# A change to a kernel

A Trainium2 kernel in raw Bass. Each change is traced through the code before it is run; then its result is given, and at the end why.

## The inputs

From the reference program:

~~~python
D_MODEL = 1024
BATCH = 1
SEQ = 512
DEPTH = 2
GRID_W = 64
CTX_LEN = 256
EPS = 1e-6
POOL_WINDOWS = (2, 4, 8, 16)
POOL_GROUPS = len(POOL_WINDOWS)
POOL_GROUP_DIM = D_MODEL // 8
POOL_WIDTH = POOL_GROUPS * POOL_GROUP_DIM
SGU_HEADS = 4
SGU_HEAD_DIM = D_MODEL // 8
SGU_WIDTH = SGU_HEADS * SGU_HEAD_DIM
CHUNK = 128
AB_IN = 2 * POOL_WIDTH + 3 * SGU_WIDTH
AB_MIX = POOL_WIDTH + SGU_WIDTH
FNET_HEADS = 4
FNET_HEAD_DIM = D_MODEL // 8
FNET_WIDTH = FNET_HEADS * FNET_HEAD_DIM
MLA_HEADS = 8
QK_NOPE = 64
QK_ROPE = 32
V_DIM = 64
Q_LORA = D_MODEL // 4
KV_LORA = D_MODEL // 8
MLA_WIDTH = MLA_HEADS * V_DIM
CD_IN = 2 * FNET_WIDTH + Q_LORA + KV_LORA + QK_ROPE + MLA_WIDTH
CD_MIX = FNET_WIDTH + MLA_WIDTH
ROPE_AXIS = QK_ROPE // 2
ROPE_BASE = 10000.0
Q_BLOCK = 128
ALPHA = (2 * DEPTH) ** 0.25
BETA = (8 * DEPTH) ** -0.25
N_EVEN = (DEPTH + 1) // 2
N_ODD = DEPTH // 2
DEPTH_2 = 1
MEM_LEN = 256
NEG_INF = -1e30
CONV_WIDTH = 512
CONV_KERNEL = 31
NSA_HEADS = 8
def setup_inputs(seed=0):
    out = dict(first_inputs(seed))
    for name, value in second_inputs(seed + 1).items():
        if name != "x":
            out[name + "_2"] = value
    return out
def setup_inputs(seed=0):
    import zlib
    import numpy as np
    out = dict(_drawn_inputs(seed))
    spreads = {}
    factors = {'ctx': 8.0,
     'c_ctx': 8.0,
     'ab_b_mod': 8.0,
     'ab_pool_scale': 8.0,
     'ab_sgu_b': 8.0,
     'ab_ln_b': 5.016,
     'cd_b_mod': 8.0,
     'cd_q_norm': 8.0,
     'cd_kv_norm': 8.0,
     'cd_w_q_up': 8.0,
     'cd_w_kv_up': 4.739,
     'cd_ln_b': 4.885,
     'mix_norm_g_2': 6.101,
     'conv_dw_b_2': 3.562,
     'conv_ln_g_2': 6.211,
     'conv_ln_b_2': 7.481,
     'cmp_pos_2': 8.0,
     'cmp_b1_2': 8.0,
     'cmp_b2_2': 8.0,
     'mem_q_norm_g_2': 8.0,
     'mem_kv_norm_g_2': 8.0,
     'peer_norm_g_2': 8.0,
     'peer_w_q_2': 4.14,
     'peer_sub_keys_2': 4.157,
     'peer_u_2': 4.603,
     'peer_v_2': 4.144,
     'final_norm_g_2': 2.823}
    for name, (base, spread) in spreads.items():
        noise = np.random.default_rng([zlib.crc32(name.encode()), seed]).standard_normal(out[name].shape)
        drawn = base * np.exp(spread * noise) if base else spread * noise
        out[name] = __import__('jax').numpy.asarray(drawn.astype(out[name].dtype))
    for name, factor in factors.items():
        out[name] = (out[name] * factor).astype(out[name].dtype)
    return out
~~~

## The kernel

This version passes the check below. Parts that the changes do not touch are left out, as marked.

~~~python
import numpy as np
import concourse.bass as bass
from concourse import mybir
from contextlib import ExitStack
D, L, LC, P = 1024, 512, 256, 128
T = L + LC
KC = D // P
EPS = 1e-6
ALPHA = 4 ** 0.25
NEG = -1e30
SEGS = [(0, L), (L, LC)]
POOL_WINDOWS = (2, 4, 8, 16)
HEADS, QK, DV = 8, 96, 64
N_CMP = 31
# ... lines 15 to 36 left out
TILE_LAST = [max(n for n in range(ITEMS) if ITEM_TILE[n] == t) for t in range(4)]
# ... lines 38 to 40 left out
    out, done = {}, 0
# ... lines 42 to 59 left out
class Jobs:
# ... lines 61 to 63 left out
    def take(self, bank):
        self.uses[bank] += 1
        return bank, self.uses[bank]
# ... lines 67 to 76 left out
def build(nc, a, out):
# ... lines 78 to 84 left out
    with ctx:
        def sem(name):
            return ctx.enter_context(nc.semaphore(name))
# ... lines 88 to 90 left out
        rows = ctx.enter_context(nc.sbuf_tensor("rows", [1, 64], fp32))
        ident = ctx.enter_context(nc.sbuf_tensor("ident", [P, P], fp32))
        ones = ctx.enter_context(nc.sbuf_tensor("ones", [P, P], fp32))
        small = ctx.enter_context(nc.sbuf_tensor("small", [P, 976], fp32))
        psum = ctx.enter_context(nc.psum_tensor("psum", [P, 8 * 512], fp32))
        def area(kb, *shape, dt=None):
            n = int(np.prod(shape))
            v = arena[:, int(kb * KB):int(kb * KB) + n]
            if dt is not None:
                v = v.bitcast(dt)
            if len(shape) == 2:
                v = v.rearrange("p (a b) -> p a b", b=shape[1])
            elif len(shape) == 3:
                v = v.rearrange("p (a b c) -> p a b c", b=shape[1], c=shape[2])
            elif len(shape) == 4:
                v = v.rearrange("p (a b c d) -> p a b c d", b=shape[1], c=shape[2], d=shape[3])
            return v
        vcol, at = {}, 0
# ... lines 109 to 111 left out
        def vc(name, i=0, n=1):
            return vec[:, vcol[name] + i:vcol[name] + i + n]
        scol = [0]
        def sm(n):
            scol[0] += n
            assert scol[0] <= 976
            return small[:, scol[0] - n:scol[0]]
# ... lines 119 to 166 left out
        QN = area(96, 4, L)
        QR = area(104, 4, L)
        KC2 = area(112, 2, 2, L)
        KS = area(120, L)
        KW = area(122, L)
        VSW = area(124, 4, 256)
        CMPW1 = area(128, 2, 16, P)
        UC = area(144, 4, L + TAPS - 1)
        CA = area(153, 4, L)
        CACC = area(161, 4, L)
        OATT = area(169, 4, L)
# ... lines 178 to 180 left out
        MASK = area(153, L)
        SM = area(88, 4, L)
        CMASK = area(181.5, 4, 32)
        RMAT = area(182, P)
        CMPW2 = area(182.5, 2, 64)
        CPOS = area(183, 2, 16)
        HD = area(183.25, 2, 64)
# ... lines 188 to 194 stand in the diff
        SB2 = area(169, 4, L)
        SQ2 = area(144, 4, L)
        TMP2 = area(156, 2, L)
        ANG = area(190, L)
        ANK = area(192, L)
        POSI = area(188, L, dt=i32)
        MEMT = X[:, :, L:T]
        MEMSQ = area(108, KC, LC)
        MK = area(32, KC, LC)
        MV = area(40, 2, D)
        MQ = area(96, 2, KC, HL)
        MO = MQ
        MP = area(160, 2, 2, LC)
        MPT = area(164, 2, 2, HL)
        RSM = area(192, LC)
# ... lines 210 to 246 left out
        sgu_tmp = sm(24)
        mx = sm(8)
        nmx = sm(8)
        rsum = sm(8)
        rinv = sm(8)
# ... lines 252 to 259 stand in the diff
        best = sm(16)
        nbest = sm(1)
        pos = sm(16).bitcast(u32)
        pa = sm(16).bitcast(u32)
        pb = sm(16).bitcast(u32)
# ... lines 265 to 279 left out
        last_rstd = sm(1)
        bank_full = [sem(f"bank_full{b}") for b in range(8)]
        bank_free = [sem(f"bank_free{b}") for b in range(8)]
        w_full = [sem(f"w_full{s}") for s in range(RING)]
        names = """w_used small_loaded inputs_loaded const_ready dve_step cond_ready mod_ab_ready mod_cd_ready
            h1_dve h1_act x_scaled sgu_stats sgu_var sgu_sqrt vn_ready ug_ready ab_const_loaded residual
            centered squared rstd_ready scaled norm_ready h_ready fft_const_loaded mla_const_loaded
            lora_sq lora_ready k_rope_ready p_max p_ready pt_used nsa_const_loaded pos_loaded angles cos_sin rooted
            uc_ready conv_pad conv_tap conv_y cmp_exp cmp_ready cmp_pt_used mix_conv
            mem_loaded mem_sq mem_ready subk_loaded fin_loaded idx_ready select_step topk_max topk_exp u_dotted
            gelu_done wgt_ready diag_ready y_full y_free fin_sq fin_sqrt fin_ready
            out_stored pq_full pq_used mem_o_used xb_ready chunks_summed last_sum last_sq last_root last_gain sgu_biased ug_biased row_used p_exp cmp_shifted mask_loaded""".split()
        S = {n: sem(n) for n in names}
        row_full = [sem(f"row_full{i}") for i in range(len(ROW_KB))]
        def bank(j, n=512, lo=0, p0=0, p1=P):
            return psum[p0:p1, j[0] * 512 + lo:j[0] * 512 + lo + n]
        def claim(pe, j):
            if j[1] > 1:
                pe.wait_ge(bank_free[j[0]], j[1] - 1)
        def done(ins, j):
            ins.then_inc(bank_full[j[0]], 1)
        def full(eng, j):
            eng.wait_ge(bank_full[j[0]], j[1])
        def freed(ins, j):
            ins.then_inc(bank_free[j[0]], 1)
        def read_out(eng, jobs):
            last = {}
            for b, n in jobs:
                last[b] = max(n, last.get(b, 0))
            for b, n in last.items():
                eng.wait_ge(bank_free[b], n)
        J = Jobs()
# ... lines 312 to 346 left out
        N1 = 32
        j_s1 = [None] * N1
        j_pt1 = [None] * N1
        j_o1 = [None] * 4
        for i in range(N1):
            j_s1[i] = J.take(2 * (i % 2))
            j_pt1[i] = J.take(4)
            if i % 8 == 0:
                j_o1[i // 8] = J.take(6 + (i // 8) % 2)
# ... lines 356 to 358 left out
        j_mk = J.turn(1)
        j_pos = J.turn(1)
        j_ln_cd = [mean_cd, J.turn(1)]
        j_mk += J.turn(1)
        j_pos += J.turn(1)
        j_rms_mix = J.turn(1)
        j_mk += J.turn(2)
# ... lines 366 to 369 left out
        j_v2 = J.turn(2)
        j_qr2 = J.turn(4)
        j_kr2 = J.turn(2)
        j_v2 += J.turn(2)
        j_hid = J.turn(2)
# ... lines 375 to 396 stand in the diff
        j_mv += [J.take(2)]
        J.align()
        j_rms_mq = J.turn(1)
        j_out2 = J.turn(8, [j_rms_mq[0][0]])
        j_mv += J.turn(2)
        j_mq = J.turn(8)
        j_s3 = [[J.take(h % 2) for h in range(4)]]
        j_pt3 = [[J.take(2 + h % 2) for h in range(4)]]
        j_o3 = [[J.take(4 + h) for h in range(4)]]
# ... lines 406 to 408 left out
        j_tx = [[J.take(k) for k in (0, 1, 2, 3)]]
        j_pq = [J.take(4)]
        j_th = [[J.take(k) for k in (5, 6, 7, 0)]]
        j_sc = [J.take(1)]
        j_pq.append(J.take(4))
        j_sc.append(J.take(2))
        j_y = [[J.take(2 * (t % 2)), J.take(2 * (t % 2) + 1)] for t in range(4)]
        for hp in range(2, HEADS2):
            j_pq.append(J.take(4))
            j_sc.append(J.take(4))
        j_s3.append([J.take(5) for _ in range(4)])
        j_pt3.append([J.take(6) for _ in range(4)])
        j_o3.append([J.take(7) for _ in range(4)])
        j_mo.append([J.take(5 + c % 2) for c in range(8)])
        j_rms_pe.append(J.take(7))
        j_tx.append([J.take(k) for k in (5, 6, 5, 6)])
        j_th.append([J.take(k) for k in (7, 5, 6, 7)])
        first_block, at = {}, 0
        for name, n in BLOCKS:
            first_block[name] = at
            at += n
        block = ctx.enter_context(nc.Block())
        @block.sync
        def _(sp):
            sp.dma_start(vec[:, :], a["vec"]).then_inc(S["small_loaded"], 16)
            sp.dma_start(rows[:, :], a["rows"]).then_inc(S["small_loaded"], 16)
            sp.dma_start(ident[:, :], a["ident"]).then_inc(S["small_loaded"], 16)
# ... lines 436 to 460 left out
        def _(pe):
# ... lines 462 to 538 left out
            for g in range(4):
                for s, (tiles, first) in enumerate(((4, 0), (2, 4))):
                    j = j_pool[2 * g + s]
                    claim(pe, j)
                    for t in range(tiles):
                        src = [q for q in (t - 1, t, t + 1) if 0 <= q < tiles]
# ... lines 545 to 649 left out
            def scores1(i):
                h, qt = 2 * (i // 8) + i % 2, i // 2 % 4
# ... lines 652 to 658 left out
            def transpose1(i):
                j = j_pt1[i]
                claim(pe, j)
                pe.wait_ge(S["p_ready"], i + 1)
# ... lines 663 to 665 left out
            def values1(i):
                hp, qt = i // 8, i // 2 % 4
                jo = j_o1[hp]
# ... lines 669 to 671 left out
                for kt in range(6):
                    for half in range(2):
# ... lines 674 to 676 left out
                        if kt == 5 and half == 0:
                            ins.then_inc(S["pt_used"], 1)
                if qt == 3:
                    done(ins, jo)
                    pe.wait_ge(bank_full[jo[0]], jo[1])
                    pe.sem_inc(S["pt_used"], 1)
                else:
                    ins.then_inc(S["pt_used"], 1)
# ... lines 685 to 696 left out
            def memory_keys(c, first, last):
                w = weights(("mem_k_lo", "mem_k_hi")[c // 4], 0)
                j = j_mk[c]
                for k in range(first, last):
# ... lines 701 to 703 left out
                    ins = mm(bank(j, LC), w[:, c % 4, k, :], MEMT[:, k, :], start=(k == 0), stop=(k == KC - 1))
                if last == KC:
# ... lines 706 to 729 left out
            for t in range(4):
                if t == 2:
                    read_out(pe, j_q2 + j_k2)
                    for c in range(4):
                        claim(pe, j_qr2[c])
                        done(mm(bank(j_qr2[c]), RMAT[:, :], QN[:, c, :], start=True, stop=True), j_qr2[c])
                    for c, src in enumerate((KS, KW)):
                        claim(pe, j_kr2[c])
                        done(mm(bank(j_kr2[c]), RMAT[:, :], src[:, :], start=True, stop=True), j_kr2[c])
# ... lines 739 to 744 left out
            for kv in range(2):
                j = j_hid[kv]
                claim(pe, j)
                for lp in range(16):
                    src = KC2[:, kv, :, 2 * lp:2 * lp + 16 * (N_CMP - 1) + 1:16]
                    ins = mm(bank(j, 2 * N_CMP), CMPW1[:, kv, lp, :], src, start=(lp == 0), stop=(lp == 15))
                done(ins, j)
            read_out(pe, j_hid)
            claim(pe, j_kct[0])
            for g in range(2):
                ins = mm(bank(j_kct[0], N_CMP, p0=64 * g, p1=64 * g + 64), CMPW2[:, 0, :], HD[:, 0, N_CMP * g:N_CMP * (g + 1)],
                         start=True, stop=True)
# ... lines 757 to 800 stand in the diff
                claim(pe, j)
                pe.wait_ge(S["p_ready"], N1 + i + 1)
# ... lines 803 to 817 stand in the diff
                else:
                    ins.then_inc(S["pt_used"], 1)
            def memory_values(b, t, first, last):
                w = weights(("mem_v_lo", "mem_v_hi")[b], 0)
                j = j_mv[2 * b + t]
                for k in range(first, last):
# ... lines 824 to 826 left out
                if last == KC:
# ... lines 828 to 830 left out
            def memory_step(i):
                if 8 <= i < 24:
                    n = i + 8
                    memory_keys(n // 4, 2 * (n % 4), 2 * (n % 4) + 2)
                elif 24 <= i < 32:
                    memory_values(0, 0, i - 24, i - 23)
# ... lines 837 to 865 stand in the diff
            chunk_sum(j_rms_mq[0], SUM2[:, :], L, 32)
            for t in range(2):
                memory_values(1, t, 0, KC)
            pe.wait_ge(S["h_ready"], 32)
# ... lines 870 to 874 left out
            read_out(pe, j_mk + j_mv + j_mq)
            def scores3(s, h):
                j = j_s3[s][h]
                claim(pe, j)
                for qt in range(2):
                    for c in range(2):
                        ins = mm(bank(j, LC, LC * qt), MQ[:, s, 2 * h + c, qt * P:(qt + 1) * P], MK[:, 2 * h + c, :],
                                 start=(c == 0), stop=(c == 1))
                done(ins, j)
            def transpose3(s, h):
                j = j_pt3[s][h]
                claim(pe, j)
                pe.wait_ge(S["p_ready"], N1 + 64 + 2 * (4 * s + h + 1))
                for kt in range(2):
                    for qt in range(2):
                        ins = nc.tensor.transpose(bank(j, P, kt * HL + qt * P), MP[:, h % 2, qt, kt * P:(kt + 1) * P], ident[:, :])
                done(ins, j)
            def values3(s, h):
# ... lines 893 to 895 left out
                for c in range(2):
                    for kt in range(2):
                        ins = mm(bank(j, HL, HL * c), MV[:, kt, h * 256 + c * P:h * 256 + (c + 1) * P], MPT[:, h % 2, kt, :],
                                 start=(kt == 0), stop=(kt == 1))
# ... lines 900 to 910 left out
            def mem_o_step(s, first, last):
                for n in range(first, last):
# ... lines 913 to 955 left out
            def weighted_rows(b):
                for i in BATCHES[b]:
# ... lines 958 to 960 left out
                    last = n == TILE_LAST[t] and e == 15
# ... lines 962 to 1018 left out
        def _(act):
            fn = nc.scalar.activation
            def copy_out(j, dst, n=512, func=ACT.Copy, p0=0, p1=P, free=True, lo=0):
                full(act, j)
                ins = fn(dst, bank(j, n, lo, p0, p1), func)
                if free:
                    freed(ins, j)
# ... lines 1026 to 1030 left out
            fn(cond[:, :, :].rearrange("p k s -> p (k s)"), vc("cond", 0, 16), ACT.Silu).then_inc(S["cond_ready"], 1)
# ... lines 1032 to 1041 left out
            for k in range(KC):
                fn(X[:, k, :], X[:, k, :], ACT.Copy, scale=ALPHA).then_inc(S["x_scaled"], 1)
# ... lines 1044 to 1057 left out
            def squares(dst, src, lo, n, kc, ready=None, r0=0):
                for k in range(kc):
                    if ready is not None:
                        act.wait_ge(ready, r0 + k + 1)
                    fn(dst[:, k, lo:lo + n], src[:, k, lo:lo + n], ACT.Square).then_inc(S["squared"], 1)
# ... lines 1063 to 1075 left out
            def modulated(s, lo, n):
                for k in range(KC):
                    act.wait_ge(S["scaled"], KC * s + k + 1)
                    fn(H[:, k, lo:lo + n], X[:, k, lo:lo + n], ACT.Identity, bias=fold_b[:, k, s:s + 1],
                       scale=fold_g[:, k, s:s + 1]).then_inc(S["h_ready"], 1)
# ... lines 1081 to 1112 left out
            for hp in range(4):
                for s, (lo, n) in enumerate(SEGS):
                    copy_out(j_kup[2 * hp + s], KT[0:64, 2 * hp, lo:lo + n], n, p1=64, free=False)
                    copy_out(j_kup[2 * hp + s], KT[0:64, 2 * hp + 1, lo:lo + n], n, p0=64, p1=P)
            for t in range(6):
                copy_out(j_vup[t], VT[:, t, :])
            def soft_exp(i, buf, n, scale, j):
                act.wait_ge(S["p_max"], i + 1)
                ins = fn(buf, bank(j, n), ACT.Exp, bias=nmx[:, i % 8:i % 8 + 1], scale=scale,
                         accum_out=rsum[:, i % 8:i % 8 + 1])
                freed(ins, j)
            def pt_out(i0, i, j, dst, n, ring=2):
                if i >= ring:
                    act.wait_ge(S["pt_used"], i0 + i - ring + 1)
# ... lines 1127 to 1130 left out
            for i in range(N1 + 1):
                if i < N1:
# ... lines 1133 to 1141 left out
            copy_out(j_mk[0], MK[:, 0, :], LC)
            root(j_ln_cd[1][0], RS2[:, :], L)
            for k in range(KC):
                act.wait_ge(S["scaled"], 16 + k + 1)
                fn(SQ[:, k, 0:L], X[:, k, 0:L], ACT.Square, bias=vc("cd_ln_b", k), scale=vc("cd_ln_g", k))\
                    .then_inc(S["squared"], 1)
            copy_out(j_mk[1], MK[:, 1, :], LC)
            root(j_rms_mix[0], RS2[:, :], L)
            for c in (2, 3):
                copy_out(j_mk[c], MK[:, c, :], LC)
# ... lines 1152 to 1155 left out
            for c in range(4):
                copy_out(j_q2[c], QN[:, c, :])
            for kv in range(2):
                j = j_k2[kv]
                for g in range(2):
                    copy_out(j, KC2[0:64, kv, g, :], p0=64 * g, p1=64 * g + 64, free=False)
                    copy_out(j, KC2[64:128, kv, g, 0:L - 1], n=L - 1, lo=1, p0=64 * g, p1=64 * g + 64, free=(g == 1))
            copy_out(j_k2[2], KS[:, :])
            copy_out(j_k2[3], KW[:, :])
            for t in range(4):
                copy_out(j_v2[t], VSW[:, t, :], 256, free=False)
                copy_out(j_v2[t], gates_tok[:, t, :], 24, ACT.Sigmoid, lo=256)
            for kv in range(2):
                read_out(act, [j_pos[kv]])
                full(act, j_hid[kv])
                freed(fn(HD[:, kv, 0:2 * N_CMP], bank(j_hid[kv], 2 * N_CMP), ACT.Gelu_apprx_tanh,
                         bias=cmp_bias[:, kv:kv + 1]), j_hid[kv])
# ... lines 1173 to 1186 stand in the diff
                    full(act, j_pt2[i - 4])
                act.wait_ge(S["p_max"], N1 + i + 1)
                fn(P2[:, i % 4, 0:n], SM[:, i % 4, 0:n], ACT.Exp, bias=nmx[:, i % 8:i % 8 + 1], scale=0.125,
                   accum_out=rsum[:, i % 8:i % 8 + 1]).then_inc(S["p_exp"], 1)
            def transposed2(i):
                n = (ITEMS2[i][1] + 1) * P
                if i >= 4:
# ... lines 1194 to 1218 stand in the diff
                            .then_inc(S["mix_conv"], 1)
            for k in range(KC):
                read_out(act, [j_out2[k]])
                fn(SQ[:, k, 0:L], X[:, k, 0:L], ACT.Square).then_inc(S["squared"], 1)
            root(j_rms_mq[0], RS2[:, :], L)
            for t in range(2):
                copy_out(j_mv[2 + t], MV[:, t, 512:D])
            for c in range(8):
                full(act, j_mq[c])
                freed(fn(MQ[:, :, c, :], bank(j_mq[c]).rearrange("p (a b) -> p a b", a=2), ACT.Copy), j_mq[c])
            def exp3(s, h):
                j = j_s3[s][h]
                c = 2 * (h % 4)
                act.wait_ge(S["p_max"], N1 + 64 + 4 * s + h + 1)
                for qt in range(2):
                    ins = fn(MP[:, h % 2, qt, :], bank(j, LC, LC * qt), ACT.Exp, bias=nmx[:, c + qt:c + qt + 1], scale=0.0625,
                             accum_out=rsum[:, c + qt:c + qt + 1])
                freed(ins, j)
            def transposed3(s, h):
                copy_out(j_pt3[s][h], MPT[:, h % 2, :, :].rearrange("p a b -> p (a b)"))
            def values_out(s, h):
                j = j_o3[s][h]
                full(act, j)
                freed(fn(MO[:, s, 2 * h:2 * h + 2, :], bank(j).rearrange("p (a b) -> p a b", a=2), ACT.Copy), j)
# ... lines 1243 to 1259 left out
            def topk_exp(n):
                act.wait_ge(S["topk_max"], n + 1)
                fn(gexp[:, :], best[:, :], ACT.Exp, bias=nbest[:, :], accum_out=gsum[:, :]).then_inc(S["topk_exp"], 1)
# ... lines 1263 to 1267 left out
            def diagonals(b):
                act.wait_ge(S["wgt_ready"], b + 1)
                for i in BATCHES[b]:
# ... lines 1271 to 1273 left out
                    fn(DIAG[i % 4], ident[:, :], ACT.Copy, scale=GATES[:, n, e:e + 1]).then_inc(S["diag_ready"], 1)
            def square(t):
                act.wait_ge(S["y_free"], t + 1)
                fn(JUNK[:, :], HTT[t][:, :], ACT.Square, accum_out=fsq[:, t:t + 1]).then_inc(S["fin_sq"], 1)
# ... lines 1278 to 1337 left out
            for q in range(2):
# ... lines 1339 to 1342 left out
                if q == 0:
                    fn(last_var[:, :], last_sq[:, 0:1], ACT.Identity, bias=eps_col[:, :], scale=1.0 / D).then_inc(S["last_root"], 1)
# ... lines 1345 to 1349 left out
            fn(HTT[3][:, 512:D], LAST_G[:, 512:D], ACT.Copy, scale=frt[:, 3:4]).then_inc(S["fin_ready"], 1)
        @block.vector
        def _(dve):
            steps = [0]
            v = nc.vector
            def link(ins):
                steps[0] += 1
                ins.then_inc(S["dve_step"], 1)
                dve.wait_ge(S["dve_step"], steps[0])
# ... lines 1359 to 1367 left out
            v.memset(ones[:, :], 1.0).then_inc(S["const_ready"], 1)
# ... lines 1369 to 1374 left out
            def modulation(job, bias, dst, ready, n=24):
                modulation_sums(job, bias, dst, 0, n)
                v.tensor_scalar(dst[:, 8:16, :], dst[:, 8:16, :], 1.0, None, ALU.add).then_inc(ready, 1)
# ... lines 1378 to 1479 left out
            def scale(rs, buf, lo, n, kc):
                for k in range(kc):
                    v.tensor_tensor(buf[:, k, lo:lo + n], buf[:, k, lo:lo + n], rs, ALU.mult).then_inc(S["scaled"], 1)
# ... lines 1483 to 1543 left out
            def row_max(i, j, n, scale):
# ... lines 1545 to 1547 left out
                v.tensor_scalar(nmx[:, c:c + 1], mx[:, c:c + 1], -scale, None, ALU.mult).then_inc(S["p_max"], 1)
            def normalise(i, j, buf, gate=None):
                c = i % 8
                if j is not None:
                    read_out(dve, [j])
                link(v.reciprocal(rinv[:, c:c + 1], rsum[:, c:c + 1]))
                if gate is None:
                    v.tensor_scalar(buf, buf, rinv[:, c:c + 1], None, ALU.mult).then_inc(S["p_ready"], 1)
                else:
                    v.tensor_scalar(buf, buf, rinv[:, c:c + 1], gate, ALU.mult, ALU.mult).then_inc(S["p_ready"], 1)
# ... lines 1558 to 1586 left out
            link(v.scalar_tensor_tensor(out=ANK[:, :], in0=ANK[:, :], scalar=-TWO_PI, in1=ANG[:, :], op0=ALU.mult, op1=ALU.add))
            link(v.tensor_scalar(ANK[:, :], ANK[:, :], np.pi / 2, None, ALU.add))
            v.tensor_scalar(ANK[:, :], ANK[:, :], PI, -PI, ALU.min, ALU.max).then_inc(S["angles"], 1)
            dve.wait_ge(S["residual"], KC)
            for c in range(8):
                j = j_cd_out[c]
                full(dve, j)
                freed(v.scalar_tensor_tensor(out=X[:, c, 0:L], in0=bank(j), scalar=mod_cd[:, 16 + c, 0:1],
                                             in1=X[:, c, 0:L], op0=ALU.mult, op1=ALU.add), j)
# ... lines 1596 to 1600 left out
            scale(RS2[:, :], X, 0, L, KC)
            for k in range(KC):
                dve.wait_ge(S["squared"], 24 + k + 1)
                v.tensor_scalar(X[:, k, 0:L], X[:, k, 0:L], vc("cd_ln_g", k), vc("cd_ln_b", k), ALU.mult, ALU.add)\
# ... lines 1605 to 1608 left out
            for kv in range(2):
                j = j_pos[kv]
                full(dve, j)
                freed(v.tensor_tensor(cmp_bias[:, kv:kv + 1], bank(j, 1), vc("cmp_b1", kv), ALU.add), j)
            conv = [0]
            def conv_taps(n):
                for _ in range(n):
                    if conv[0] == 4 * TAPS:
                        return
                    tap, c = divmod(conv[0], 4)
                    src = UC[:, c, tap:tap + L]
                    w = vec[:, vcol["conv_w"] + c * TAPS + tap:vcol["conv_w"] + c * TAPS + tap + 1]
                    if tap == 0:
                        if c == 0:
                            dve.wait_ge(S["uc_ready"], 4)
                            dve.wait_ge(S["conv_pad"], 1)
                        ins = v.tensor_scalar(CACC[:, c, :], src, w, vc("conv_b", c), ALU.mult, ALU.add)
                    else:
                        dve.wait_ge(S["conv_tap"], conv[0] - 3)
                        ins = v.scalar_tensor_tensor(out=CACC[:, c, :], in0=src, scalar=w, in1=CACC[:, c, :],
                                                     op0=ALU.mult, op1=ALU.add)
                    conv[0] += 1
                    if tap == TAPS - 1:
                        ins.then_inc(S["conv_y"], 1)
                    else:
                        ins.then_inc(S["conv_tap"], 1)
            conv_taps(4 * TAPS - 32)
            dve.wait_ge(S["cos_sin"], 2)
            for n_, j in enumerate(j_qr2 + j_kr2):
                raw = QN[:, n_, :] if n_ < 4 else (KS, KW)[n_ - 4][:, :]
                dst = QR[:, n_, :] if n_ < 4 else raw
                tmp = TMP2[:, n_ % 2, :]
                full(dve, j)
                link(v.tensor_tensor(tmp, bank(j), SIN[:, :], ALU.mult))
# ... lines 1643 to 1711 stand in the diff
            freed(v.tensor_copy(OATT[:, 3, :], bank(j)), j)
            for c in range(8):
                j = j_out2[c]
                full(dve, j)
                freed(v.tensor_tensor(X[:, c, 0:L], bank(j), X[:, c, 0:L], ALU.add), j)
# ... lines 1717 to 1720 left out
            def row_max3(s, h):
# ... lines 1722 to 1724 left out
                link(v.reduce_max(mx[:, c:c + 2], bank(j).rearrange("p (a b) -> p a b", a=2), axis=AX))
                v.tensor_scalar(nmx[:, c:c + 2], mx[:, c:c + 2], -0.0625, None, ALU.mult).then_inc(S["p_max"], 1)
            def normalise3(s, h):
                c = 2 * (h % 4)
                read_out(dve, [j_s3[s][h]])
                link(v.reciprocal(rinv[:, c:c + 2], rsum[:, c:c + 2]))
                for qt in range(2):
                    v.tensor_scalar(MP[:, h % 2, qt, :], MP[:, h % 2, qt, :], rinv[:, c + qt:c + qt + 1], None, ALU.mult)\
                        .then_inc(S["p_ready"], 1)
# ... lines 1734 to 1739 left out
            for c in range(8):
                j = j_mo[0][c]
                full(dve, j)
                freed(v.tensor_tensor(X[:, c, 0:HL], bank(j, HL), X[:, c, 0:HL], ALU.add), j)
# ... lines 1744 to 1747 left out
            def second_half(b):
# ... lines 1749 to 1753 left out
                for c in range(8):
                    j = j_mo[1][c]
                    if b == MEM_O_END[c] + 2:
# ... lines 1757 to 1759 left out
                        freed(v.tensor_tensor(XB[:, c, :], bank(j, HL), XB[:, c, :], ALU.add), j)
# ... lines 1761 to 1826 left out
            def dots(b):
                for i in BATCHES[b]:
                    dve.wait_ge(row_full[ROW_PLACE[i]], 16 * ROW_USE[i])
                    u = ROW[ROW_PLACE[i]][:, 0:D]
                    v.tensor_tensor_reduce(out=u, in0=u, in1=HNT[ITEM_TILE[i // 16]][:, :], scale=1.0, scalar=0.0,
                                           op0=ALU.mult, op1=ALU.add, accum_out=DOTS[:, i:i + 1]).then_inc(S["u_dotted"], 1)
# ... lines 1833 to 1877 left out
            for q in range(2):
                half = slice(512 * q, 512 * q + 512)
                full(dve, j_y[3][q])
                v.tensor_tensor(HTT[3][:, half], HTT[3][:, half], bank(j_y[3][q]), ALU.add).then_inc(S["last_sum"], 1)
# ... lines 1882 to 1893 left out
        def _(pool):
# ... lines 1895 to 1938 left out
            g.memset(UC[:, :, 0:TAPS - 1], 0.0).then_inc(S["conv_pad"], 1)
            read_out(pool, j_ca + j_cb)
            for c in range(4):
                g.tensor_tensor(UC[:, c, TAPS - 1:], CA[:, c, :], SB2[:, c, :], ALU.mult).then_inc(S["uc_ready"], 1)
            pool.wait_ge(S["uc_ready"], 4)
# ... lines 1944 to 1978 left out
def constants():
# ... lines 1980 to 1983 left out
        lo, hi = np.clip(t - w // 2, 0, L), np.clip(t + w - w // 2, 0, L)
# ... lines 1985 to 2011 left out
    return {"pool_band": band.reshape(P, -1), "dft_c": dft_c.astype(f), "dft_l": dft_l.reshape(P, -1).astype(f),
            "rope": rope.reshape(P, -1), "rope_swap": swap, "nsa_swap": nsa_swap, "inv_freq": inv_freq,
            "mask": mask.astype(f), "cmp_mask": cmp_mask.reshape(P, -1).astype(f),
            "cmp_valid": (q >= 31).astype(f)[:, None], "iota16": np.tile(np.arange(16, dtype=f), (P, 1)),
# ... lines 2016 to 2093 left out
~~~

## The check

Each version is built for the chip and then run in the instruction-level simulator with its race detector on. The run must end, and the outputs must be finite and agree with the reference within bounds. A version can fail by a data race, a semaphore race, a deadlock, NaN or inf, wrong values, a read of memory that it has not written, or a refusal by the build. The simulator fills memory that was never written with NaN and refuses most reads of bytes that still belong to an earlier tile.

## Change 1, to the kernel above

~~~diff
--- before.py
+++ after.py
@@ -188,7 +188,7 @@
         KCT = area(184.5, P)
         VCT = area(184, P)
         RS2 = area(185, L)
-        PC = area(187, 4, 32)
+        PC = area(187, 8, 32)
         PTC = area(188, L)
         P2 = area(72, 4, L)
         PT2 = area(80, 4, L)
@@ -252,8 +252,8 @@
         gates_tok = sm(96).rearrange("p (t n) -> p t n", n=24)
         cmp_bias = sm(2)
         spare_col = sm(1)
-        cmx = sm(4)
-        csum = sm(4)
+        cmx = sm(8)
+        csum = sm(8)
         tval = sm(32)
         tidx = sm(32).bitcast(u32)
         tidf = sm(32)
@@ -375,22 +375,20 @@
         j_kct = J.turn(1)
         j_vct = J.turn(1)
         HEAD2 = [(jj, g) for jj in range(4) for g in range(2)]
-        ITEMS2 = [(hh, qt, br) for hh in range(8) for qt in range(4) for br in range(2)]
-        j_cs = [None] * 8
-        j_cpt = [None] * 8
+        ITEMS2 = [(2 * jj + g, qt, br) for jj in range(4) for qt in range(4) for br in range(2) for g in range(2)]
+        j_cs = [None] * 4
+        j_cpt = [None] * 4
         j_s2 = [None] * 64
         j_pt2 = [None] * 64
         j_o2 = [None] * 4
-        for hh in range(8):
-            if hh % 2 == 0:
-                j_o2[hh // 2] = J.take(6 + (hh // 2) % 2)
-            j_cs[hh] = J.take(5)
-            j_cpt[hh] = J.take(5)
-            if hh == 5:
-                j_ln_cv_var = J.take(5)
-            for m in range(8):
-                j_s2[8 * hh + m] = J.take((8 * hh + m) % 2)
-                j_pt2[8 * hh + m] = J.take(3 + (8 * hh + m) % 2)
+        for jj in range(4):
+            j_o2[jj] = J.take(6 + jj % 2)
+            j_cs[jj] = J.take(5)
+            j_cpt[jj] = J.take(5)
+        j_ln_cv_var = J.take(5)
+        for i in range(64):
+            j_s2[i] = J.take(i % 2)
+            j_pt2[i] = J.take(3 + i % 2)
         j_mk += [J.take(2) for _ in range(4)]
         j_mv = [J.take(2)]
         j_ln_cv = [[J.take(2)], [j_ln_cv_var]]
@@ -757,44 +755,49 @@
             done(ins, j_kct[0])
             claim(pe, j_vct[0])
             for g in range(2):
-                mm(bank(j_vct[0], 64, 64 * g, p1=N_CMP), ones[0:1, 0:N_CMP], rows[0:1, 0:64], start=True, stop=False)
-                ins = mm(bank(j_vct[0], 64, 64 * g, p1=N_CMP), HD[:, 1, N_CMP * g:N_CMP * (g + 1)], CMPW2[:, 1, :],
+                mm(bank(j_vct[0], 64, 64 * g, p0=64 * g, p1=64 * g + N_CMP), ones[0:1, 0:N_CMP], rows[0:1, 0:64], start=True, stop=False)
+                ins = mm(bank(j_vct[0], 64, 64 * g, p0=64 * g, p1=64 * g + N_CMP), HD[:, 1, N_CMP * g:N_CMP * (g + 1)], CMPW2[:, 1, :],
                          start=False, stop=True)
             done(ins, j_vct[0])
             read_out(pe, j_v2 + j_kct + j_vct + j_qr2 + j_kr2)
-            def cmp_scores(hh):
-                jj, g = HEAD2[hh]
-                j = j_cs[hh]
-                claim(pe, j)
+            def cmp_scores(jj, g):
+                j = j_cs[jj]
+                if g == 0:
+                    claim(pe, j)
                 r = 64 * g
                 for qt in range(4):
-                    ins = mm(bank(j, P, P * qt), QN[r:r + 64, jj, qt * P:(qt + 1) * P], KCT[r:r + 64, :],
+                    ins = mm(bank(j, N_CMP, 32 * (4 * g + qt)), QN[r:r + 64, jj, qt * P:(qt + 1) * P], KCT[r:r + 64, 0:N_CMP],
                              start=True, stop=True)
+                if g == 1:
+                    done(ins, j)
+            def cmp_transpose(jj):
+                j = j_cpt[jj]
+                claim(pe, j)
+                pe.wait_ge(S["cmp_ready"], jj + 1)
+                for qt in range(4):
+                    for g in range(2):
+                        ins = nc.tensor.transpose(bank(j, P, qt * P, p0=0, p1=N_CMP), PC[:, 4 * g + qt, 0:N_CMP],
+                                                  ident[:, :])
                 done(ins, j)
-            def cmp_transpose(hh):
-                j = j_cpt[hh]
-                claim(pe, j)
-                pe.wait_ge(S["cmp_ready"], hh + 1)
-                for qt in range(4):
-                    ins = nc.tensor.transpose(bank(j, P, qt * P, p1=N_CMP), PC[:, qt, 0:N_CMP], ident[:, :])
-                done(ins, j)
-            def cmp_values(hh):
-                jj, g = HEAD2[hh]
-                jo = j_o2[hh // 2]
-                if hh % 2 == 0:
-                    claim(pe, jo)
-                read_out(pe, [j_cpt[hh]])
-                mm(bank(jo, L, p0=64 * g, p1=64 * g + 64), VCT[0:N_CMP, 64 * g:64 * g + 64], PTC[0:N_CMP, :],
-                   start=True, stop=False).then_inc(S["cmp_pt_used"], 1)
-            def scores2(i):
-                hh, qt, br = ITEMS2[i]
-                jj, g = HEAD2[hh]
-                r, n = 64 * g, (qt + 1) * P
-                j = j_s2[i]
-                claim(pe, j)
-                src = KW if br else KS
-                q = QR[r:r + 64, jj, qt * P:(qt + 1) * P]
-                done(mm(bank(j, n), q, src[r:r + 64, 0:n], start=True, stop=True), j)
+            def cmp_values(jj):
+                jo = j_o2[jj]
+                claim(pe, jo)
+                read_out(pe, [j_cpt[jj]])
+                for g in range(2):
+                    r = 64 * g
+                    ins = mm(bank(jo, L, p0=r, p1=r + 64), VCT[r:r + N_CMP, r:r + 64], PTC[r:r + N_CMP, :],
+                             start=True, stop=False)
+                ins.then_inc(S["cmp_pt_used"], 1)
+            def scores2(p):
+                for i in (2 * p, 2 * p + 1):
+                    claim(pe, j_s2[i])
+                for i in (2 * p, 2 * p + 1):
+                    hh, qt, br = ITEMS2[i]
+                    jj, g = HEAD2[hh]
+                    r, n = 64 * g, (qt + 1) * P
+                    src = KW if br else KS
+                    q = QR[r:r + 64, jj, qt * P:(qt + 1) * P]
+                    done(mm(bank(j_s2[i], n), q, src[r:r + 64, 0:n], start=True, stop=True), j_s2[i])
             def transpose2(i):
                 hh, qt, br = ITEMS2[i]
                 j = j_pt2[i]
@@ -803,15 +806,18 @@
                 for kt in range(qt + 1):
                     ins = nc.tensor.transpose(bank(j, P, kt * P), P2[:, i % 4, kt * P:(kt + 1) * P], ident[:, :])
                 done(ins, j)
-            def values2(i):
-                hh, qt, br = ITEMS2[i]
-                jj, g = HEAD2[hh]
+            def values2(p):
+                hh, qt, br = ITEMS2[2 * p]
                 jo = j_o2[hh // 2]
-                read_out(pe, [j_pt2[i]])
+                last = p % 8 == 7
+                read_out(pe, j_pt2[2 * p:2 * p + 2])
                 for kt in range(qt + 1):
-                    ins = mm(bank(jo, P, qt * P, p0=64 * g, p1=64 * g + 64), VSW[:, kt, P * br + 64 * g:P * br + 64 * g + 64],
-                             PT2[:, i % 4, kt * P:(kt + 1) * P], start=False, stop=(i % 8 == 7 and kt == qt))
-                if i % 16 == 15:
+                    for g in range(2):
+                        ins = mm(bank(jo, P, qt * P, p0=64 * g, p1=64 * g + 64), VSW[:, kt, P * br + 64 * g:P * br + 64 * g + 64],
+                                 PT2[:, (2 * p + g) % 4, kt * P:(kt + 1) * P], start=False, stop=(last and kt == qt))
+                        if kt == qt and g == 0:
+                            ins.then_inc(S["pt_used"], 1)
+                if last:
                     done(ins, jo)
                     pe.wait_ge(bank_full[jo[0]], jo[1])
                     pe.sem_inc(S["pt_used"], 1)
@@ -837,29 +843,35 @@
                 elif 42 <= i < 50:
                     memory_values(0, 1, i - 42, i - 41)
             scores2(0)
+            cmp_scores(0, 0)
+            cmp_scores(0, 1)
             scores2(1)
-            cmp_scores(0)
-            scores2(2)
-            scores2(3)
-            for i in range(64):
-                transpose2(i)
-                if i % 8 == 0:
-                    cmp_transpose(i // 8)
-                if i >= 2:
-                    values2(i - 2)
-                if i % 8 == 1:
-                    cmp_values(i // 8)
-                if i % 8 == 4 and i < 56:
-                    cmp_scores(i // 8 + 1)
-                if i == 34:
+            for p in range(32):
+                if p < 30:
+                    scores2(p + 2)
+                if p % 8 == 2 and p < 24:
+                    cmp_scores(p // 8 + 1, 0)
+                transpose2(2 * p)
+                transpose2(2 * p + 1)
+                if p % 8 == 2 and p < 24:
+                    cmp_scores(p // 8 + 1, 1)
+                if p == 0:
+                    cmp_transpose(0)
+                if p % 8 == 5 and p < 24:
+                    cmp_transpose(p // 8 + 1)
+                if p == 1:
+                    cmp_values(0)
+                if p % 8 == 6 and p < 24:
+                    cmp_values(p // 8 + 1)
+                if p >= 1:
+                    values2(p - 1)
+                if p == 17:
                     norm_sum(j_ln_cv[0][0], CACC, 0, L, 4, S["conv_y"], 0)
-                if i == 41:
+                if p == 22:
                     norm_sum(j_ln_cv[1][0], SQ2, 0, L, 4, S["squared"], 32)
-                memory_step(i)
-                if i < 60:
-                    scores2(i + 4)
-            values2(62)
-            values2(63)
+                memory_step(2 * p)
+                memory_step(2 * p + 1)
+            values2(31)
             pe.wait_ge(S["mix_conv"], 4)
             read_out(pe, j_o2)
             output("out2", j_out2, MIX3, SEGS[:1])
@@ -1173,14 +1185,16 @@
             act.wait_ge(S["conv_pad"], 1)
             full(act, j_kct[0])
             freed(fn(KCT[:, 0:N_CMP], bank(j_kct[0], N_CMP), ACT.Identity, bias=vc("cmp_b2")), j_kct[0])
-            copy_out(j_vct[0], VCT[0:N_CMP, :], P, p1=N_CMP)
-            def cmp_exp(hh):
-                act.wait_ge(S["cmp_shifted"], hh + 1)
+            copy_out(j_vct[0], VCT[0:N_CMP, 0:64], 64, p1=N_CMP, free=False)
+            copy_out(j_vct[0], VCT[64:64 + N_CMP, 64:P], 64, p0=64, p1=64 + N_CMP, lo=64)
+            def cmp_exp(jj):
+                act.wait_ge(S["cmp_shifted"], jj + 1)
                 fn(PC[:, :, 0:N_CMP], PC[:, :, 0:N_CMP], ACT.Exp, scale=0.125).then_inc(S["cmp_exp"], 1)
-            def cmp_pt(hh):
-                if hh:
-                    act.wait_ge(S["cmp_pt_used"], hh)
-                copy_out(j_cpt[hh], PTC[0:N_CMP, :], p1=N_CMP)
+            def cmp_pt(jj):
+                if jj:
+                    act.wait_ge(S["cmp_pt_used"], jj)
+                copy_out(j_cpt[jj], PTC[0:N_CMP, :], p1=N_CMP, free=False)
+                copy_out(j_cpt[jj], PTC[64:64 + N_CMP, :], p0=64, p1=64 + N_CMP)
             def exp2(i):
                 n = (ITEMS2[i][1] + 1) * P
                 if i >= 4:
@@ -1194,25 +1208,29 @@
                     act.wait_ge(S["pt_used"], N1 + i - 3)
                 copy_out(j_pt2[i], PT2[:, i % 4, 0:n], n)
             exp2(0)
+            exp2(1)
             cmp_exp(0)
-            for i in range(65):
-                if i + 1 < 64:
-                    exp2(i + 1)
-                if i >= 1:
-                    transposed2(i - 1)
-                    if (i - 1) % 8 == 0:
-                        cmp_pt((i - 1) // 8)
-                if i % 8 == 6 and i < 56:
-                    cmp_exp(i // 8 + 1)
-                if i in (12, 16, 20, 24):
-                    copy_out(j_mk[i // 4 + 1], MK[:, i // 4 + 1, :], LC)
-                if i == 37:
+            for p in range(32):
+                for i in (2 * p + 2, 2 * p + 3):
+                    if i < 64:
+                        exp2(i)
+                for i in (2 * p, 2 * p + 1):
+                    transposed2(i)
+                if p == 0:
+                    cmp_pt(0)
+                if p % 8 == 3 and p < 24:
+                    cmp_exp(p // 8 + 1)
+                if p % 8 == 5 and p < 24:
+                    cmp_pt(p // 8 + 1)
+                if p in (6, 8, 10, 12):
+                    copy_out(j_mk[p // 2 + 1], MK[:, p // 2 + 1, :], LC)
+                if p == 18:
                     squares(SQ2, CACC, 0, L, 4, S["centered"], 24)
-                if i == 43:
+                if p == 22:
                     root(j_ln_cv[1][0], RS2[:, :], L)
-                if i in (32, 50):
-                    copy_out(j_mv[i // 50], MV[:, i // 50, 0:512])
-                if i == 49:
+                if p in (16, 25):
+                    copy_out(j_mv[p // 25], MV[:, p // 25, 0:512])
+                if p == 25:
                     for c in range(4):
                         act.wait_ge(S["scaled"], 24 + c + 1)
                         fn(CACC[:, c, :], CACC[:, c, :], ACT.Silu, bias=vc("conv_ln_b", c), scale=vc("conv_ln_g", c))\
@@ -1643,69 +1661,81 @@
                 link(v.tensor_tensor(dst, raw, COS[:, :], ALU.mult))
                 freed(v.tensor_tensor(dst, dst, tmp, ALU.add), j)
                 read_out(dve, [j])
-            def cmp_shift(hh):
-                j = j_cs[hh]
+            def cmp_shift(jj):
+                j = j_cs[jj]
                 full(dve, j)
-                s3 = bank(j, 4 * P).rearrange("p (t n) -> p t n", n=P)[:, :, 0:N_CMP]
+                s3 = bank(j, 256).rearrange("p (t n) -> p t n", n=32)[:, :, 0:N_CMP]
                 pc = PC[:, :, 0:N_CMP]
-                if hh:
-                    full(dve, j_cpt[hh - 1])
-                freed(v.tensor_tensor(pc, s3, CMASK[:, :, 0:N_CMP], ALU.add), j)
+                if jj:
+                    full(dve, j_cpt[jj - 1])
+                v.tensor_tensor(pc[:, 0:4, :], s3[:, 0:4, :], CMASK[:, :, 0:N_CMP], ALU.add)
+                freed(v.tensor_tensor(pc[:, 4:8, :], s3[:, 4:8, :], CMASK[:, :, 0:N_CMP], ALU.add), j)
                 read_out(dve, [j])
                 link(v.reduce_max(cmx[:, :], pc, axis=AX))
-                v.tensor_tensor(pc, pc, cmx[:, :].rearrange("p (t o) -> p t o", o=1).to_broadcast([P, 4, N_CMP]),
+                v.tensor_tensor(pc, pc, cmx[:, :].rearrange("p (t o) -> p t o", o=1).to_broadcast([P, 8, N_CMP]),
                                 ALU.subtract).then_inc(S["cmp_shifted"], 1)
-            def cmp_normalise(hh):
-                jj, g = HEAD2[hh]
-                head = 4 * g + jj
-                dve.wait_ge(S["cmp_exp"], hh + 1)
+            def cmp_normalise(jj):
+                dve.wait_ge(S["cmp_exp"], jj + 1)
                 link(v.reduce_sum(csum[:, :], PC[:, :, 0:N_CMP], axis=AX))
                 link(v.reciprocal(csum[:, :], csum[:, :]))
-                link(v.tensor_tensor(csum[:, :], csum[:, :], gates_tok[:, :, 3 * head], ALU.mult))
-                link(v.tensor_scalar(csum[:, 0:1], csum[:, 0:1], vc("cmp_valid"), None, ALU.mult))
+                for g in range(2):
+                    ins = v.tensor_tensor(csum[:, 4 * g:4 * g + 4], csum[:, 4 * g:4 * g + 4], gates_tok[:, :, 3 * (4 * g + jj)],
+                                          ALU.mult)
+                link(ins)
+                for g in range(2):
+                    ins = v.tensor_scalar(csum[:, 4 * g:4 * g + 1], csum[:, 4 * g:4 * g + 1], vc("cmp_valid"), None, ALU.mult)
+                link(ins)
                 v.tensor_tensor(PC[:, :, 0:N_CMP], PC[:, :, 0:N_CMP],
-                                csum[:, :].rearrange("p (t o) -> p t o", o=1).to_broadcast([P, 4, N_CMP]), ALU.mult)\
+                                csum[:, :].rearrange("p (t o) -> p t o", o=1).to_broadcast([P, 8, N_CMP]), ALU.mult)\
                     .then_inc(S["cmp_ready"], 1)
-            def masked_max(i):
-                c, n, j = i % 8, (ITEMS2[i][1] + 1) * P, j_s2[i]
-                full(dve, j)
-                freed(v.tensor_tensor_reduce(out=SM[:, i % 4, 0:n], in0=bank(j, n), in1=MASK[:, L - n:L], scale=1.0, scalar=-3.0e38,
-                                             op0=ALU.add, op1=ALU.max, accum_out=mx[:, c:c + 1]), j)
-                read_out(dve, [j])
-                v.tensor_scalar(nmx[:, c:c + 1], mx[:, c:c + 1], -0.125, None, ALU.mult).then_inc(S["p_max"], 1)
+            def masked_max(p):
+                for i in (2 * p, 2 * p + 1):
+                    c, n, j = i % 8, (ITEMS2[i][1] + 1) * P, j_s2[i]
+                    full(dve, j)
+                    freed(v.tensor_tensor_reduce(out=SM[:, i % 4, 0:n], in0=bank(j, n), in1=MASK[:, L - n:L], scale=1.0,
+                                                 scalar=-3.0e38, op0=ALU.add, op1=ALU.max, accum_out=mx[:, c:c + 1]), j)
+                c = 2 * p % 8
+                read_out(dve, j_s2[2 * p:2 * p + 2])
+                v.tensor_scalar(nmx[:, c:c + 2], mx[:, c:c + 2], -0.125, None, ALU.mult).then_inc(S["p_max"], 2)
+            def weigh2(p):
+                c = 2 * p % 8
+                dve.wait_ge(S["p_exp"], 2 * p + 2)
+                link(v.reciprocal(rinv[:, c:c + 2], rsum[:, c:c + 2]))
+                for i in (2 * p, 2 * p + 1):
+                    hh, qt, br = ITEMS2[i]
+                    jj, g = HEAD2[hh]
+                    at = 3 * (4 * g + jj) + 1 + br
+                    buf = P2[:, i % 4, 0:(qt + 1) * P]
+                    v.tensor_scalar(buf, buf, rinv[:, i % 8:i % 8 + 1], gates_tok[:, qt, at:at + 1], ALU.mult, ALU.mult)\
+                        .then_inc(S["p_ready"], 1)
             read_out(dve, j_v2)
             dve.wait_ge(S["mask_loaded"], 16)
             masked_max(0)
+            cmp_shift(0)
             masked_max(1)
-            cmp_shift(0)
-            masked_max(2)
             cmp_normalise(0)
-            for i in range(64):
-                hh, qt, br = ITEMS2[i]
-                jj, g = HEAD2[hh]
-                head = 4 * g + jj
-                dve.wait_ge(S["p_exp"], i + 1)
-                normalise(N1 + i, None, P2[:, i % 4, 0:(qt + 1) * P], gates_tok[:, qt, 3 * head + 1 + br:3 * head + 2 + br])
-                if i + 3 < 64:
-                    masked_max(i + 3)
-                if i % 8 == 5 and i < 56:
-                    cmp_shift(hh + 1)
-                if i < 32:
-                    conv_taps(1)
-                if i % 8 == 7 and i < 63:
-                    cmp_normalise(hh + 1)
-                if i % 16 == 3 and i > 3:
-                    j = j_o2[i // 16 - 1]
+            for p in range(32):
+                weigh2(p)
+                if p < 30:
+                    masked_max(p + 2)
+                if p % 8 == 2 and p < 24:
+                    cmp_shift(p // 8 + 1)
+                if p < 16:
+                    conv_taps(2)
+                if p % 8 == 4 and p < 24:
+                    cmp_normalise(p // 8 + 1)
+                if p % 8 == 1 and p > 1:
+                    j = j_o2[p // 8 - 1]
                     full(dve, j)
-                    freed(v.tensor_copy(OATT[:, i // 16 - 1, :], bank(j)), j)
-                if i == 35:
+                    freed(v.tensor_copy(OATT[:, p // 8 - 1, :], bank(j)), j)
+                if p == 17:
                     dve.wait_ge(S["conv_y"], 4)
                     center(j_ln_cv[0][0], CACC, 0, L, 4, 512)
-                if i == 42:
+                if p == 22:
                     variance(j_ln_cv[1][0], 512, L)
-                if i == 44:
+                if p == 23:
                     inverse(RS2[:, :], L)
-                if i == 46:
+                if p == 24:
                     scale(RS2[:, :], CACC, 0, L, 4)
             j = j_o2[3]
             full(dve, j)
~~~

### Trace

1. Diff inventory.
 - `PC` grows from 4x32 to 8x32 floats at 187. `cmx` and `csum` grow to 8 columns.
 - `ITEMS2` interleaves g. `j_cs` and `j_cpt` shrink to 4 jobs on bank 5, with the variance job last there. `j_o2` stays on banks 6/7, `j_s2` on 0/1, `j_pt2` on 3/4.
 - PE: `vct` g=1 moves to partitions 64..94. `cmp_scores` writes 31-wide blocks, `cmp_transpose` covers both g, `cmp_values` reads rows 64g, and `scores2`/`values2` become paired. The loop runs 32 pairs.
 - ACT: `VCT` and `PTC` are copied in two halves, and the schedule is paired.
 - DVE: 8-block shift and normalise, paired `masked_max`, new `weigh2`.

2. Space. `PC` takes 256 fp32, 1 KiB, so 187 to 188. `RS2` holds 185..187 and `PTC` starts at 188, so the printed areas only touch. `small` gains 8 columns against 976. The other `sm` calls are left out, so that total cannot be formed.

3. Item numbering. i = 16*jj + 4*qt + 2*br + g, p = 8*jj + 2*qt + br. Item 0 is (hh0, qt0, br0), item 1 is (hh1, qt0, br0), item 35 is (hh5, qt0, br1), item 63 is (hh7, qt3, br1). Both members of a pair share qt and br, which `values2` assumes. `hh // 2` gives jj. Consistent.

4. Bank order. Does issue match take order? Bank 5: cs0, cpt0 (p=0), cs1 (p=2), cpt1 (p=5), cs2 (10), cpt2 (13), cs3 (18), cpt3 (21), variance (22). Bank 2: keys 4..7 for i 8..23, values(0,0) for 24..31, mean at p=17, values(0,1) for 42..49, equal to the take order. Bank 6: `j_o2[2]` is claimed at p=14, and DVE frees `j_o2[0]` at its p=9, after PE finishes pair 7 at p=8. All match.

5. Semaphore counts. `values2(p)` adds one on the g=0 matmul with kt==qt and one at the end, by `ins.then_inc` or by `sem_inc` after `bank_full`. That is 2 per pair, 64 in total. ACT waits `N1 + i - 3` before item i: item 4 waits for N1+1, reached by item 0's final read of `PT2[0]`. The Trainium skill's TensorE page says matmuls complete in program order, so the increment covers earlier reads.

6. SM and P2 reuse. `masked_max(2)` overwrites SM 0 and 1 after `weigh2(0)` waited for `p_exp` 2, so both exps have read them. `exp2(4)` waits for `full(j_pt2[0])`, so the transpose has read P2. Pair 31 has no successor. `p_max` rises by 2 once both `nmx` columns are written, and item 63 waits for N1+64. The later memory waits start at N1+64+1. Closed.

7. Could the start deadlock? PE issues scores2(0), cmp_scores(0,0), cmp_scores(0,1), scores2(1). DVE runs masked_max(0), cmp_shift(0), masked_max(1), cmp_normalise(0). ACT runs exp2(0), exp2(1), cmp_exp(0). Each wait points to an earlier item. At p=2, cs1 needs cpt0 freed by ACT at p=0, after transposes 0 and 1. At DVE p=2, cmp_shift(1) needs PE transposes 4 and 5, which need `weigh2(2)`, already issued. At p=21, cpt3 needs `cmp_normalise(3)` from DVE p=20. No cycle.

8. DVE compressed path. `s3` reads 8 blocks of 32 in 256 columns, and PE writes block `4*g+qt`, columns 0..30. `CMASK` has 4 blocks, used once per g. The `freed` on the second add and `read_out` precede `reduce_max`. VectorE is strict FIFO, so the first add is finished too. Gate index `3*(4*g+jj)` fits each four-column slice. `cmp_valid` hits columns 0 and 4, the qt=0 blocks. Correct.

9. `cmp_scores(0,0)` and `cmp_scores(0,1)` are adjacent, on rows 0..63 and 64..127, both into bank 5 on all partitions. Might they collide? The Trainium skill's PSUM page says different row tiles must not write one bank x quadrant together. In the loop two transposes stand between the halves; at the start nothing does. Whether the detector models overlap between two TensorE writes is not shown. This remains a possible fault.

10. `vct`. g=1 writes partitions 64..94, columns 64..127, and ACT copies `VCT[64:64 + N_CMP, 64:P]` with `p0=64`, `lo=64`. `cmp_values` reads `VCT[r:r + N_CMP, r:r + 64]`. Every byte read has its writer.

11. `cmp_transpose`. The line is `nc.tensor.transpose(bank(j, P, qt * P, p0=0, p1=N_CMP), PC[:, 4 * g + qt, 0:N_CMP]`. Does g=1 land at partitions 64..94, where ACT takes it with `PTC[64:64 + N_CMP, :]` and `p0=64, p1=64 + N_CMP`? For qt=0, g=0 writes partitions 0..30, columns 0..127; g=1 then writes exactly the same place. The same holds for qt=1, 2 and 3. `p0` does not depend on g. After the job, rows 0..30 hold g=1's probabilities and g=0's are lost. Nothing writes partitions 64..94.

12. What ACT then reads. Bank 5, partitions 64..94, columns 0..255 hold this jj's raw compressed scores, apart from column 31 of each block. Those gaps and columns 256..511 hold earlier jobs' results. Bank 5 is part of the one raw `psum` tensor and the earlier `J.turn` jobs cycle over the banks, so the bytes are most likely written and finite. The Trainium skill's PSUM page says `first_mm` clears bits and keeps data, so the old numbers are readable. `bank_full` orders the read after all PE work there, so no race comes from it.

13. Consequence. `cmp_values` multiplies g=0's values by g=1's probabilities, and g=1's values by raw scores and leftovers instead of gated probabilities. This happens for all four jj and for every query. `j_o2` accumulates it, `OATT` carries it, and `out2` adds it to X.

14. Weighing. The misplaced transpose is certain on every schedule, corrupts the compressed branch of all 8 heads and gives finite numbers. The adjacent row-tile pair in step 9 is only a possible conflict, and the unseen `small` total is an open remainder. The forecast is finite wrong outputs caused by `p0=0` in `cmp_transpose`.

Verdict before the run: it gives wrong values (chance of passing: 3 in 100).

### Result

The version failed with a data race.

~~~text
PsumBankConflict: PSUM bank conflict (core 0): PE WRITE(psum) and the earlier PE WRITE(psum) both use PSUM bank 5, partitions 0-31, and nothing orders them: the earlier instruction is PE instruction #1824 and engine PE is only synchronized with PE instructions through #1818. PSUM collision: two Tensor Engine matmuls from different row tiles (stationary operands at SBUF partitions 0 and 64, tiling mode 64x128) write the same PSUM bank quadrant (partitions 0-127 and 0-127) without ordering. The PE array runs different row tiles of one tiling mode concurrently; on trn2 this is NRT error 1004 (PSUM_COLLISION) at 4 or more fp32 columns per matmul and silently wrong sums at 1-2 columns.
Prior Instruction I-2628 :  PE Matmult out=[dt.float32@psum_set+2656:[[4096, 128], [1, 31]]] in=[dt.float32@arena_set+47232:[[49984, 64], [1, 31]], dt.float32@arena_set+24960:[[49984, 64], [1, 128]]] start_tensor_calc=True stop_tensor_calc=True tile_size=(64, 128) tile_position=(0, 0) 
Current Instruction I-2629 :  PE Matmult out=[dt.float32@psum_set+2688:[[4096, 128], [1, 31]]] in=[dt.float32@arena_set+3246208:[[49984, 64], [1, 31]], dt.float32@arena_set+3223552:[[49984, 64], [1, 128]]] start_tensor_calc=True stop_tensor_calc=True tile_size=(64, 128) tile_position=(64, 0) 
~~~

## Trying a fix

Step 9: instructions I-2628 and I-2629 are g=0's qt=3 and g=1's qt=0 matmuls in bank 5. One repair is to order g=0 before g=1, at the start and, without resting on a mode change, in the loop. Step 11's `p0=0` fault needs mending too.

~~~diff
--- before.py
+++ after.py
@@ -777,5 +777,5 @@
                 for qt in range(4):
                     for g in range(2):
-                        ins = nc.tensor.transpose(bank(j, P, qt * P, p0=0, p1=N_CMP), PC[:, 4 * g + qt, 0:N_CMP],
+                        ins = nc.tensor.transpose(bank(j, P, qt * P, p0=64 * g, p1=64 * g + N_CMP), PC[:, 4 * g + qt, 0:N_CMP],
                                                   ident[:, :])
                 done(ins, j)
@@ -843,8 +843,8 @@
                 elif 42 <= i < 50:
                     memory_values(0, 1, i - 42, i - 41)
+            cmp_scores(0, 0)
             scores2(0)
-            cmp_scores(0, 0)
+            scores2(1)
             cmp_scores(0, 1)
-            scores2(1)
             for p in range(32):
                 if p < 30:
@@ -855,4 +855,5 @@
                 transpose2(2 * p + 1)
                 if p % 8 == 2 and p < 24:
+                    full(pe, j_pt2[2 * p + 1])
                     cmp_scores(p // 8 + 1, 1)
                 if p == 0:
~~~

`scores2(1)` claims banks that DVE frees only after `scores2(0)` completes, behind g=0's compressed scores. In the loop, `full` waits for a transpose issued after g=0. Neither wait depends on g=1, so no cycle arises, and no job count changes. The transposes now fill partitions 64 to 94. The remaining risks are the small total, unseen users of the upper half of `PC`, and how the detector follows PE completion order. Chance of passing: 85 in 100.

The patched version was refused by the build.

~~~text
DOES NOT COMPILE: (Matmult: I-2650)Source Kernel "kernel:"File "kernel.py",line 779 [INTERNAL_ERROR] [NCC_IBIR151] PSUM partition on transpose matrix multiplication outputs must be 0, got partition 64 instead!
[cut]
~~~

### A second try, on top of the first

The first try's patch fell short in `cmp_transpose`. The build stopped before the simulator, so this run does not show whether the new order of `cmp_scores` cures the bank 5 conflict. NCC_IBIR151 says that a transpose's PSUM output must start at partition 0, "got partition 64 instead". With `p0=64 * g`, the g=0 transposes start at 0, and the four of g=1 start at 64, which this instruction may not do. Yet `PTC[64:64 + N_CMP, :]` is copied from those partitions and `cmp_values` needs it beside VCT's rows 64 to 94. One repair is to move the data there by an instruction that may write at partition 64. A plain matmul computes lhsT.T @ rhs, and the `vct` matmuls already use outputs at 64. With PC's 31 columns stationary and `ident` moving, it gives the same 31x128 block.

~~~diff
--- before.py
+++ after.py
@@ -777,6 +777,6 @@
                 for qt in range(4):
                     for g in range(2):
-                        ins = nc.tensor.transpose(bank(j, P, qt * P, p0=64 * g, p1=64 * g + N_CMP), PC[:, 4 * g + qt, 0:N_CMP],
-                                                  ident[:, :])
+                        ins = mm(bank(j, P, qt * P, p0=64 * g, p1=64 * g + N_CMP), PC[:, 4 * g + qt, 0:N_CMP],
+                                 ident[:, :], start=True, stop=True)
                 done(ins, j)
             def cmp_values(jj):
~~~

Multiplying by the identity writes each probability block at its own partitions, and a matmul may start at 64. All eight use start=True on disjoint column and partition ranges. A later start clears bits but keeps data, so no block is lost. Job and semaphore counts stay the same. The risks are fp32 matmul rounding, which the bounds should absorb, the 31-row operands at 64 in `cmp_values`, and the bank 5 ordering, not yet simulated. Chance of passing: 82 in 100.

The patched version passed the check.

The run confirms that the patched version builds and passes, though it was not run on a chip. At the start, the claims in `scores2(1)` now order the two halves, so the patch cures the fault. In the loop, `full` makes PE wait for a transpose issued after g=0 to complete. No run tested that wait alone, so its need is not proven. The paired compressed path stays.

## Why change 1 failed

The rule is step 9's, from the message and the Trainium skill's PSUM page: different row tiles of one tiling mode must not write one bank and quadrant unordered, disjoint columns included. In the passing kernel each head had its own bank-5 job, so a `claim` on `bank_free` lay between them. Its transposes all started at partition 0, where `cmp_values` read them. These matmuls write 31 columns, and the message gives error 1004 on trn2 for 4 or more, so the fault is one for the chip too.

The trace in hindsight. Step 9 reached the faulty pair and the right rule, then set it aside with "Whether the detector models overlap between two TensorE writes is not shown". Step 14 ranked it as "only a possible conflict". Step 9 itself had noted that nothing stands between the halves at the start. The check names a race detector, and the cited page calls the collision a hardware error. With `claim` only under `if g == 0` and the two calls adjacent at the start, no wait orders the pair.

The ranking also ignored time: the pair issues before any `cmp_transpose`, so it is met first.

Step 11's fault is sound by the code, though its wrong values were never run. `p0=0, p1=N_CMP` sends both g to the same rows, while ACT reads partitions 64 to 94. Moving the transposes' output to partition 64 was refused by the build; the patched version writes both halves by matmuls against `ident`.

Step 8 inferred that the first add is finished from "VectorE is strict FIFO". The patched version keeps those lines and passes.

To carry over. When two matmuls of different row tiles of one tiling mode, here with stationary operands at partitions 0 and 64, write the same PSUM bank and quadrant, look for a completion wait or an explicit drain between them, even at disjoint columns; merging two jobs into one can remove it. An unordered pair met early outranks a later wrong-value fault.
